# A change to a kernel

A Trainium2 kernel in Tile for eight cores. Each change is traced through the code before it is run; then its result is given, and at the end why.

## The inputs

From the reference program:

~~~python
D_MODEL = 1024
BATCH = 1
SEQ = 1024
DEPTH = 2
GRID_W = 64
CTX_LEN = 256
HEAD_DIM = 64
NA_HEADS = 6
NA_DIM = NA_HEADS * HEAD_DIM
NA_ROWS = 8
NA_COLS = 16
NA_QBLOCK = 16
NA_KSPAN = 32
HG_HEADS = 6
HG_DK = 64
HG_DV = 64
HG_DIM = HG_HEADS * HG_DV
HG_CHUNK = 64
CONV_DIM = 256
CONV_WIDTH = 3
MIX_DIM = NA_DIM + HG_DIM + CONV_DIM
N_EXPERTS = 16
EXPERT_DIM = 512
EC_CAPACITY_FACTOR = 2
ROPE_BASE = 10000.0
NORM_EPS = 1e-6
N_MOD = 6
kernel_name = 'hybrid_na_hgrn2_shortconv_ecmoe_dit'
_drawn_inputs = setup_float32
def setup_float32(seed: int = 0) -> dict:
    key = jax.random.key(0)
    ks = jax.random.split(key, 20)
    nrm = jax.random.normal
    d = D_MODEL
    in_cols = sum(_in_sizes())
    return {
        'x': nrm(ks[0], (BATCH, SEQ, d), jnp.float32),
        'c': nrm(ks[1], (BATCH, d), jnp.float32),
        'ctx': nrm(ks[2], (BATCH, CTX_LEN, d), jnp.float32),
        'c_ctx': nrm(ks[3], (d,), jnp.float32),
        'w_mod': nrm(ks[4], (DEPTH, d, N_MOD * d), jnp.float32) * (0.5 * d ** -0.5),
        'b_mod': 0.02 * nrm(ks[5], (DEPTH, N_MOD * d), jnp.float32),
        'norm1_w': 1.0 + 0.1 * nrm(ks[6], (DEPTH, d), jnp.float32),
        'w_in': nrm(ks[7], (DEPTH, d, in_cols), jnp.float32) * d ** -0.5,
        'na_q_norm': 1.0 + 0.1 * nrm(ks[8], (DEPTH, HEAD_DIM), jnp.float32),
        'na_k_norm': 1.0 + 0.1 * nrm(ks[9], (DEPTH, HEAD_DIM), jnp.float32),
        'na_rpb': 0.5 * nrm(ks[10], (DEPTH, NA_HEADS, 2 * NA_ROWS - 1, 2 * NA_COLS - 1), jnp.float32),
        'hg_lb_logits': nrm(ks[11], (2, DEPTH, HG_HEADS * HG_DK), jnp.float32),
        'hg_norm': 1.0 + 0.1 * nrm(ks[12], (DEPTH, HG_DV), jnp.float32),
        'conv_w': nrm(ks[13], (DEPTH, CONV_WIDTH, CONV_DIM), jnp.float32) * CONV_WIDTH ** -0.5,
        'w_out': nrm(ks[14], (DEPTH, MIX_DIM, d), jnp.float32) * MIX_DIM ** -0.5,
        'norm2_w': 1.0 + 0.1 * nrm(ks[15], (DEPTH, d), jnp.float32),
        'w_router': nrm(ks[16], (DEPTH, d, N_EXPERTS), jnp.float32) * d ** -0.5,
        'w_exp_gate': nrm(ks[17], (DEPTH, N_EXPERTS, d, EXPERT_DIM), jnp.float32) * d ** -0.5,
        'w_exp_up': nrm(ks[18], (DEPTH, N_EXPERTS, d, EXPERT_DIM), jnp.float32) * d ** -0.5,
        'w_exp_down': nrm(ks[19], (DEPTH, N_EXPERTS, EXPERT_DIM, d), jnp.float32) * EXPERT_DIM ** -0.5,
    }
def setup_float32(seed=0):
    import zlib
    import numpy as np
    out = dict(_drawn_inputs(seed))
    spreads = {}
    factors = {'ctx': 2.939, 'na_q_norm': 8.0, 'na_k_norm': 8.0, 'na_rpb': 6.267, 'hg_norm': 3.305}
    for name, (base, spread) in spreads.items():
        noise = np.random.default_rng([zlib.crc32(name.encode()), seed]).standard_normal(out[name].shape)
        drawn = base * np.exp(spread * noise) if base else spread * noise
        out[name] = jnp.asarray(drawn.astype(out[name].dtype))
    for name, factor in factors.items():
        out[name] = (out[name] * factor).astype(out[name].dtype)
    return out
def setup_inputs():
    return {k: jnp.asarray(v).astype(jnp.bfloat16) for k, v in setup_float32(0).items()}
~~~

## The kernel

This version passes the check below. Parts that the changes do not touch are left out, as marked.

~~~python
import numpy as np
import ml_dtypes
import concourse.bass as bass
from concourse import mybir
BF = mybir.dt.bfloat16
F32 = mybir.dt.float32
AF = mybir.ActivationFunctionType
ALU = mybir.AluOpType
AX = mybir.AxisListType
G8 = [list(range(8))]
T, C, TC = 128, 32, 160
RB = 4
NEG = -1e30
FMIN = float(np.exp(-9.0))
def _tap(nc, name, ap):
    pass
# ... lines 17 to 27 left out
def _tables():
    t = {}
    eye = np.eye(128, dtype=np.float32)
    rot = np.zeros((128, 128), np.float32)
# ... lines 32 to 35 left out
        rot[src, m] = -1.0 if blk % 2 == 0 else 1.0
    bones = np.kron(np.eye(2), np.ones((64, 64))).astype(np.float32) / 64.0
    mk = np.zeros((128, 2, 128), np.float32)
    s = np.arange(128)
    same = (s[:, None] // 32) == (s[None, :] // 32)
    mk[:, 0] = same & (s[:, None] <= s[None, :])
    mk[:, 1] = same & (s[:, None] >= s[None, :])
# ... lines 43 to 49 stand in the diff
    cnt = np.tile(128.0 * (7 - np.arange(8, dtype=np.float32)), (128, 1))
    t["cf"] = np.concatenate([eye, rot, cnt], axis=1)
    t["cbf"] = np.concatenate([t["cbf"], rst.astype(ml_dtypes.bfloat16)], axis=1)
    inv = 10000.0 ** (-np.arange(16, dtype=np.float32) / 16.0)
    pc = np.zeros((8, 128, 320 + 192), np.float32)
    nam = np.full((8, 128, 10, 64), NEG, np.float32)
    for c in range(8):
# ... lines 57 to 72 left out
        kb = min(max(c - 2, 0), 3)
        for q in range(128):
            r, col = 2 * c + q // 64, q % 64
            rs = min(max(r - 4, 0), 8)
# ... lines 77 to 83 stand in the diff
def kernel(tc, ins, outs):
    nc = tc.nc
    V, S, Gp, PE = nc.vector, nc.scalar, nc.gpsimd, nc.tensor
    tabs = {k: nc.inline_tensor(v, name="tab_" + k) for k, v in _tables().items()}
    pid = nc.partition_id()
    kb = (0xFE40 >> (pid * 2)) % 4
    def exch(items):
        with tc.collective(replica_groups=G8, shared_outs=[it[0] for it in items], sems=len(items)) as cc:
            incs = []
            for sem, (o, i, kind, pat) in zip(cc.sems, items):
                incs.append(cc.remote_dma_broadcast_einops(o, i, remote_sem=sem, **{kind: pat}))
            for sem, inc, it in zip(cc.sems, incs, items):
                cc.wait_inc(sem, inc, acquire=[it[0]])
    from contextlib import ExitStack
    es = ExitStack()
    with es:
        cp = es.enter_context(tc.sbuf_pool(name="cp", bufs=1))
        wp = es.enter_context(tc.sbuf_pool(name="wp", bufs=1))
        xp = es.enter_context(tc.sbuf_pool(name="xp", bufs=1))
        ps = es.enter_context(tc.psum_pool(name="ps", bufs=1))
        def b1(shape=(128, 512), dt=F32):
            return ps.tile(list(shape), dt, name="b1", tag="b1", bufs=4)
        def b2(shape=(128, 1024), dt=F32):
            return ps.tile(list(shape), dt, name="b2", tag="b2", bufs=2)
# ... lines 108 to 114 left out
        nam = cp.tile([128, 640], BF, name="nam")
# ... lines 116 to 119 left out
        eps = cp.tile([128, 1], F32, name="eps")
        bones1 = cp.tile([128, 1], BF, name="bones1")
        lb = cp.tile([128, 6], F32, name="lb")
        omlb = cp.tile([128, 6], F32, name="omlb")
        khat = cp.tile([128, 6, 4, 160], BF, name="khat")
        qbd = cp.tile([128, 6, 5, 4, 2, 8], BF, name="qbd")
# ... lines 126 to 131 stand in the diff
        identf, rot, rst = cf[:, 0:128], cf[:, 128:256], cbf[:, 2176:3136]
        cosT, sinT = pcs[:, 0:160], pcs[:, 160:320]
        segm = pcs[:, 320:512].rearrange("p (g d s) -> p g d s", g=2, d=6)
        rel1 = (0x02444468 >> (pid * 4)) % 16
        rp = nc.dram_tensor("rp", [2, 6, 26, 128], BF)
# ... lines 137 to 143 left out
        def load_mc(l, eng):
            mc = cp.tile([128, 2, 6, 8], F32, name="mc", tag="mc", bufs=2)
# ... lines 146 to 148 left out
        def ring(src, gate=None):
            w = wp.tile([128, 8, 384], BF, name="win", tag="win", bufs=RB)
            n = src.shape[2]
            if gate is not None:
                Gp.tensor_copy(w[0:1, 0, 0:1], gate)
            nc.sync.dma_start(out=w[:, :, 0:n], in_=src)
            return w
        def load_wm(l):
            v_ = ins["w_mod"][l].rearrange("(p k) n -> p k n", k=8)
            return [ring(v_[:, :, 384 * hf:384 * hf + 384]) for hf in range(2)]
        WORD = [1, 0, 2, 4, 5, 6, 3, 8, 9, 7]
        def load_win(l, gate=None, i0=0, i1=10, out=None):
            v_ = ins["w_in"][l].rearrange("(p k) n -> p k n", k=8)
            out = {} if out is None else out
            for i, ci in list(enumerate(WORD))[i0:i1]:
                out[ci] = ring(v_[:, :, ci * 384:(ci + 1) * 384], gate if i < RB else None)
            return out
        def load_wo(l):
            v_ = ins["w_out"][l].rearrange("(b p) n -> p b n", p=128)
# ... lines 168 to 186 left out
        with tc.manual_schedule(engines={ET.SP, ET.Activation, ET.DVE, ET.Pool, ET.PE}):
# ... lines 188 to 220 left out
            nc.scalar.dma_start(out=pcs[:], in_=tabs["pc"][bass.ds(pid, 1)].rearrange("a p f -> (a p) f"))
            nc.scalar.dma_start(out=rp[:].rearrange("l h r q -> (l h) (r q)"), in_=zt[:])
        load_win(0, None, RB, 10, wins[0])
        nc.scalar.dma_start(out=nam[:], in_=tabs["nam"][bass.ds(pid, 1)].rearrange("a p f -> (a p) f"))
        with nc.allow_non_contiguous_dma("small"):
# ... lines 226 to 231 stand in the diff
        V.tensor_tensor(lb[:], lb[:], omlb[:], ALU.add)
# ... lines 233 to 247 stand in the diff
                nc.scalar.dma_start(out=gr[:], in_=modd[l][0:1, lo:lo + 1024].to_broadcast([128, 1024]))
                if last:
                    return gr, None
# ... lines 251 to 272 stand in the diff
            with tc.sbuf_pool(name="ap%d" % l, bufs=1, reuse_waits="tile") as ap:
# ... lines 274 to 287 stand in the diff
                        ss = ap.tile([128, 1], F32, name="ss", tag="ss", bufs=2)
                        S.activation(xn[0:np_], xt[:], AF.Square, accum_out=ss[0:np_])
                        rstd_(ss[0:np_], ss[0:np_], 1.0 / 1024)
                        V.tensor_scalar(xn[0:np_], xt[:], ss[0:np_], None, ALU.mult)
                    for kk in range(2):
                        pt = b1()
# ... lines 294 to 296 left out
                        for k4 in range(4):
                            k = kk * 4 + k4
                            src = pt[:, k4 * np_:(k4 + 1) * np_]
                            dst = outs_[:, k, col0:col0 + np_]
# ... lines 301 to 309 left out
                def pfeat(ci, out):
                    w = wins[l][ci]
                    for b in range(3):
                        for k in range(8):
                            PE.matmul(out[:, b * 160:(b + 1) * 160], lhsT=w[:, k, b * 128:(b + 1) * 128], rhs=hT[:, k, :], start=(k == 0), stop=(k == 7), skip_group_check=True)
                def ptok(ci):
                    w = wins[l][ci]
                    pl, pc_ = b1(), b1()
                    for k in range(8):
                        PE.matmul(pl[:, 0:384], lhsT=hT[:, k, 0:128], rhs=w[:, k, :], start=(k == 0), stop=(k == 7))
# ... lines 320 to 325 stand in the diff
                    p = b1()
                    pfeat(ci, p)
                    S.activation(raw[:, 3 * n:3 * n + 3].rearrange("p b t -> p (b t)"), p[:, 0:480], AF.Copy)
                    S.activation(sq[:, 3 * n:3 * n + 3].rearrange("p b t -> p (b t)"), p[:, 0:480], AF.Square)
                pms, prt = b2(), b2()
                for n in (1, 0):
                    PE.matmul(pms[:, n * 512:n * 512 + 480], lhsT=bones, rhs=sq[:, 3 * n:3 * n + 3], start=True, stop=True)
                    PE.matmul(prt[:, n * 512:n * 512 + 480], lhsT=rw[:, n], rhs=raw[:, 3 * n:3 * n + 3], start=True, stop=True)
                rs = ap.tile([128, 2, 480], F32, name="rs", tag="f960", bufs=4)
# ... lines 335 to 341 stand in the diff
                qkT = ap.tile([128, 6, 160], BF, name="qkT")
                V.tensor_tensor(qkT[:].rearrange("p b t -> p (b t)"), t2[:].rearrange("p n b t -> p (n b t)"), rs[:].rearrange("p n f -> p (n f)"), ALU.mult)
                _tap(nc, "qkT%d" % l, qkT[:])
                pl, pc_ = ptok(2)
                v_l = ap.tile([128, 384], BF, name="v_l", tag="v_l")
                v_c = ap.tile([32, 384], BF, name="v_c", tag="v_c")
                S.activation(v_l[:], pl[:, 0:384], AF.Copy)
                V.tensor_copy(v_c[:], pc_[0:32, 0:384])
                kall = ap.tile([128, 3, 1024], BF, name="kall", tag="k6", bufs=2)
                kct = ap.tile([128, 3, 256], BF, name="kct")
                vall = ap.tile([128, 8, 384], BF, name="vall", tag="k6", bufs=2)
                vcd = nc.dram_tensor("vcd%d" % l, [256, 384], BF)
                exch([
                    (kall[:], qkT[:, 3:6, 0:128], "repeat", "R p b t -> S p b (R t)"),
                    (kct[:], qkT[:, 3:6, 128:160], "repeat", "R p b t -> S p b (R t)"),
                    (vcd[:], v_c[:], "repeat", "R p f -> S (R p) f"),
                    (vall[:], v_l[:], "repeat", "R p f -> S p R f"),
# ... lines 359 to 389 stand in the diff
                S.activation(i_l[:], pl[:, 0:384], AF.Copy)
                S.activation(i_c[:], pc_[0:32, 0:384], AF.Copy)
                for c in range(4):
                    Gp.tensor_copy(vbd[32 * c:32 * c + 32, :, c], i_l[32 * c:32 * c + 32, :].rearrange("p (h v) -> p h v", h=6))
                ph = b1()
                pfeat(3, ph)
                hq = ap.tile([128, 480], BF, name="hq")
# ... lines 397 to 441 stand in the diff
                Gp.tensor_tensor(v32(xi, 1), tot[1].to_broadcast([128, 15, 32]), v32(ee, 1), ALU.subtract)
                qin = ap.tile([128, 960], BF, name="qin")
                kbr = ap.tile([128, 960], BF, name="kbr", tag="h960", bufs=2)
                S.activation(qin[:, 0:480], pp[:, 0:480], AF.Exp)
                S.activation(qin[:, 480:960], xi[:, 480:960], AF.Exp)
# ... lines 447 to 463 left out
                S.activation(pcl[:], pcl[:], AF.Exp)
                qc = ap.tile([128, 6, 4, 32], BF, name="qc")
                Gp.tensor_tensor(qc[:], qin[:].rearrange("p (d c s) -> p d c s", d=6, c=5)[:, :, 0:4], pcl[:].unsqueeze(3).to_broadcast([128, 6, 4, 32]), ALU.mult)
                ptl = b1((128, 6, 128), BF)
                ptc = b1((32, 6, 128), BF)
# ... lines 469 to 476 stand in the diff
                for d2 in range(3):
                    pkv = b1()
                    for dd in range(2):
                        d_ = 2 * d2 + dd
                        for hh in range(2):
# ... lines 482 to 500 left out
                kvall = [ap.tile([128, 8, 6, 64], BF, name="kva%d" % g_, tag="k6", bufs=2) for g_ in range(2)]
# ... lines 502 to 515 left out
                bg = ap.tile([128, 2, 160], BF, name="bg")
                S.activation(u_s[:].rearrange("p b t -> p (b t)"), pb_[:, 160:480], AF.Copy)
                S.activation(bg[:].rearrange("p b t -> p (b t)"), pa[:, 0:320], AF.Copy)
                for b, src in ((0, pa[:, 320:480]), (1, pb_[:, 0:160])):
                    V.tensor_tensor(zp[:, b, 1:129], src[:, 0:128], u_s[:, b, 0:128], ALU.mult)
                    V.tensor_tensor(zp[:, b, 131:163], src[:, 128:160], u_s[:, b, 128:160], ALU.mult)
                zs = ap.tile([128, 2, 4], BF, name="zs")
                for i, col in enumerate((1, 128, 131, 162)):
# ... lines 524 to 551 stand in the diff
                    for dd in range(2):
                        d_ = 2 * d2 + dd
# ... lines 554 to 558 left out
                if not last:
                    pscc = b1()
                    for d_ in range(6):
                        o4 = pscc[0:32, d_ * 64:d_ * 64 + 64].rearrange("p (h b t) -> p h b t", h=2, b=4)
                        for b in range(4):
                            PE.matmul(o4[:, :, b], lhsT=khat[:, d_, b, 128:160], rhs=qbd[:, d_, 4, b], start=True, stop=True, skip_group_check=True)
# ... lines 565 to 570 stand in the diff
                        q3 = slice(3 * d_, 3 * d_ + 3)
                        for g_, pos in ((0, pl_), (1, pc2)):
# ... lines 573 to 589 left out
                    for d_ in range(2):
                        q3 = slice(3 * d_, 3 * d_ + 3)
                        plan = ((0, 8 if d_ == 0 else 0), (1, 0 if d_ == 0 else 8)) if tg == 0 else ((1, 0 if d_ == 0 else 8),)
                        for gi, (g_, pos) in enumerate(plan):
                            wk = ap.tile([128, 8, 3, 64], BF, name="wk", tag="f960", bufs=4)
                            eng = V if gi == 0 else Gp
# ... lines 596 to 598 left out
                    sc = ap.tile([128, 6, 64], BF, name="sc%d" % tg, tag="v_l" if tg == 0 else "sc1")
                    S.activation(sc[:].rearrange("p d v -> p (d v)"), pst[:, 0:384], AF.Copy)
                    return sc
                sc_l = core_state(0)
# ... lines 603 to 609 stand in the diff
                    pr, hh = h // 2, h % 2
                    rr = slice(64 * hh, 64 * hh + 64)
                    oc = slice(pr * 64, pr * 64 + 64)
# ... lines 613 to 637 left out
                for np_, p, mx, gs in outs_o:
# ... lines 639 to 641 left out
                    for hh in range(2):
                        S.activation(yv[:, hh], p[hh][0:np_, 0:192].rearrange("p (h v) -> p h v", h=3), AF.Square)
                    ms = ap.tile([128, 6], F32, name="ms", tag="ms", bufs=2)
                    V.tensor_reduce(ms[0:np_], y2, AX.X, ALU.add)
                    rstd_(ms[0:np_], ms[0:np_], 1.0 / 64)
# ... lines 647 to 680 stand in the diff
                _tap(nc, "mixk%d" % l, mixk[:])
                if not last:
                    pco = b1()
                    for hs in ((0, 1, 2, 3), (4, 5)):
                        n_ = len(hs) * 32
                        sp = b1()
                        for i, h in enumerate(hs):
                            pr, hh = h // 2, h % 2
                            rr = slice(64 * hh, 64 * hh + 64)
                            PE.matmul(sp[32 * i:32 * i + 32, 0:256], lhsT=qkT[rr, pr, 128:160], rhs=kct[rr, pr], start=True, stop=True, skip_group_check=True, tile_position=(64 * hh, 32 * i))
                        nm = ap.tile([128, 1], F32, name="nmc", tag="nm", bufs=3)
                        V.tensor_reduce(nm[0:n_], sp[0:n_, 0:256], AX.X, ALU.max)
                        V.tensor_scalar(nm[0:n_], nm[0:n_], -0.125, None, ALU.mult)
                        pb = ap.tile([128, 256], BF, name="pbc", tag="pbc", bufs=2)
# ... lines 695 to 726 left out
            with tc.sbuf_pool(name="ep%d" % l, bufs=1, reuse_waits="tile") as ap:
# ... lines 728 to 804 left out
                    at = ap.tile([16, 128], F32, name="at", tag="at", bufs=2)
# ... lines 806 to 954 left out
~~~

## The check

Each version is built for the chip and then run in the instruction-level simulator with its race detector on. The run must end, and the outputs must be finite and agree with the reference within bounds. A version can fail by a data race, a semaphore race, a deadlock, NaN or inf, wrong values, a read of memory that it has not written, or a refusal by the build. The simulator fills memory that was never written with NaN and refuses most reads of bytes that still belong to an earlier tile. Tile gives a tile its slot at its first write; tiles of one tag take their slots in the order in which the code first writes them, while other ready work may be reordered; a deadlock over slots is found when the kernel is built. The race detector takes semaphore waits and drains, with what follows from them, as order. Queue order serves between TensorE's matmuls and transposes, except in the row-tile case below; on another engine it does not order a compute instruction's write after an earlier compute instruction's read, whatever the distance. It also counts as data races, when nothing orders them, two engines on one PSUM bank and 32-partition quadrant, reads included; two matmuls from different row tiles of one tiling mode into one bank and quadrant; and two Pool instructions in which different Q7 cores both read or both write the same 16 partitions, the cores being counted from each operand's start partition. A wait on an engine's compute instruction covers its earlier compute instructions. Most reads of SBUF or PSUM bytes last written under another tensor's name are refused, padding included.

## Change 1, to the kernel above

~~~diff
--- before.py
+++ after.py
@@ -43,7 +43,7 @@
     gm = np.repeat(mk, 6, axis=1)
     iota = np.tile(np.arange(128, dtype=np.float32), (128, 1))
     thr = np.where(s[None, :] < s[:, None], -1e-37, 0.0).astype(np.float32)
-    flip = np.kron(np.eye(2), np.eye(64)[::-1]).astype(np.float32)
+    flip = 8.0 * np.kron(np.eye(2), np.eye(64)[::-1]).astype(np.float32)
     t["cbf"] = np.concatenate([eye, bones, gm.reshape(128, -1), iota, thr, flip], axis=1).astype(ml_dtypes.bfloat16)
     rst = np.ones((128, 960), np.float32)
     rst[:, ::32] = 0
@@ -77,7 +77,7 @@
             w0 = min(max(col - 8, 0), 48)
             for j in range(10):
                 if rs <= 2 * kb + j < rs + 8:
-                    nam[c, q // 64 * 64 + 63 - q % 64, j, w0:w0 + 16] = 0
+                    nam[c, q, j, w0:w0 + 16] = 0
     t["pc"] = pc
     t["nam"] = nam.reshape(8, 128, 640).astype(ml_dtypes.bfloat16)
     return t
@@ -126,6 +126,12 @@
         vbd = cp.tile([128, 6, 4, 64], BF, name="vbd")
         zp = cp.tile([128, 2, 164], BF, name="zp")
         zed = cp.tile([128, 10, 8], BF, name="zed")
+        nw = cp.tile([128, 2, 2, 8], BF, name="nw")
+        qkw = cp.tile([128, 2, 2], BF, name="qkw")
+        cw_ = cp.tile([128, 2, 3, 2], BF, name="cw")
+        hgw2 = cp.tile([128, 128], BF, name="hgw2")
+        rws = cp.tile([128, 2, 2, 128], F32, name="rws")
+        cosws = cp.tile([128, 2, 2, 160], F32, name="cosws")
         identb, bones = cbf[:, 0:128], cbf[:, 128:256]
         gmask = cbf[:, 256:256 + 1536]
         iota, thr, flip = cbf[:, 1792:1920], cbf[:, 1920:2048], cbf[:, 2048:2176]
@@ -226,6 +232,20 @@
             for d_ in range(2):
                 for l in range(2):
                     nc.scalar.dma_start(out=lg[:, d_, l], in_=ins["hg_lb_logits"][d_, l].rearrange("(b p) -> p b", p=128))
+            for l in range(2):
+                nc.scalar.dma_start(out=nw[:, l, 0], in_=ins["norm1_w"][l].rearrange("(p k) -> p k", k=8))
+                nc.scalar.dma_start(out=nw[:, l, 1], in_=ins["norm2_w"][l].rearrange("(p k) -> p k", k=8))
+                for n, nm in enumerate(("na_q_norm", "na_k_norm")):
+                    for hf in range(2):
+                        nc.scalar.dma_start(out=qkw[64 * hf:64 * hf + 64, l, n:n + 1], in_=ins[nm][l].unsqueeze(1))
+                for j in range(3):
+                    nc.scalar.dma_start(out=cw_[:, l, j], in_=ins["conv_w"][l, j].rearrange("(b p) -> p b", p=128))
+        nc.scalar.dma_start(out=hgw2[:], in_=ins["hg_norm"][:].rearrange("l v -> (l v)").unsqueeze(0).to_broadcast([128, 128]))
+        V.tensor_scalar(hgw2[:], hgw2[:], 0.5, None, ALU.mult)
+        for l in range(2):
+            for n in range(2):
+                V.tensor_scalar(rws[:, l, n], rot, qkw[:, l, n:n + 1], None, ALU.mult)
+                V.tensor_scalar(cosws[:, l, n], cosT, qkw[:, l, n:n + 1], None, ALU.mult)
         V.tensor_tensor(lbd[:].rearrange("p (d b) -> p d b", d=2), lg[:, :, 1], lg[:, :, 0], ALU.subtract)
         sigmoid_(lb[:], lbd[:])
         V.tensor_scalar(omlb[:], lb[:], -0.5, 0.5, ALU.mult, ALU.add)
@@ -233,15 +253,11 @@
         for l in range(2):
             last = l == 1
             nt = T if last else TC
-            lp = es.enter_context(tc.sbuf_pool(name="lp%d" % l, bufs=1)) if False else None
             mc = mcs[l]
-            nw = cp.tile([128, 2, 8], BF, name="nw")
-            nc.scalar.dma_start(out=nw[:, 0], in_=ins["norm1_w"][l].rearrange("(p k) -> p k", k=8))
-            nc.scalar.dma_start(out=nw[:, 1], in_=ins["norm2_w"][l].rearrange("(p k) -> p k", k=8))
             aco = cp.tile([128, 2, 2, 8], F32, name="aco")
             for n in range(2):
                 for v in range(2):
-                    V.scalar_tensor_tensor(aco[:, n, v], mc[:, v, 3 * n + 1], 1.0, nw[:, n], ALU.add, ALU.mult)
+                    V.scalar_tensor_tensor(aco[:, n, v], mc[:, v, 3 * n + 1], 1.0, nw[:, l, n], ALU.add, ALU.mult)
             def gate_rows(pool, n):
                 lo = 2048 + 3072 * n
                 gr = pool.tile([128, 1024], F32, name="gr", tag="r4", bufs=2)
@@ -251,22 +267,7 @@
                 grc = pool.tile([32, 1024], F32, name="grc", tag="r4", bufs=2)
                 nc.scalar.dma_start(out=grc[:], in_=modd[l][1:2, lo:lo + 1024].to_broadcast([32, 1024]))
                 return gr, grc
-            qkw = cp.tile([128, 2], BF, name="qkw")
-            cw = cp.tile([128, 3, 2], BF, name="cw")
-            with nc.allow_non_contiguous_dma("small"):
-                for n, nm in enumerate(("na_q_norm", "na_k_norm")):
-                    for hf in range(2):
-                        nc.scalar.dma_start(out=qkw[64 * hf:64 * hf + 64, n:n + 1], in_=ins[nm][l].unsqueeze(1))
-                for j in range(3):
-                    nc.scalar.dma_start(out=cw[:, j], in_=ins["conv_w"][l, j].rearrange("(b p) -> p b", p=128))
-            hgw = cp.tile([128, 64], BF, name="hgw")
-            nc.scalar.dma_start(out=hgw[:], in_=ins["hg_norm"][l:l + 1, :].to_broadcast([128, 64]))
-            Gp.tensor_scalar(hgw[:], hgw[:], 0.5, None, ALU.mult)
-            rw = cp.tile([128, 2, 128], F32, name="rw")
-            cosw = cp.tile([128, 2, 160], F32, name="cosw")
-            for n in range(2):
-                V.tensor_scalar(rw[:, n], rot, qkw[:, n:n + 1], None, ALU.mult)
-                V.tensor_scalar(cosw[:, n], cosT, qkw[:, n:n + 1], None, ALU.mult)
+            rw, cosw, cw, hgw = rws[:, l], cosws[:, l], cw_[:, l], hgw2[:, 64 * l:64 * l + 64]
             ex, exd = [], []
             for e in range(2):
                 ex.append((xp.tile([128, 8, 512], BF, name="wg%d" % e, tag="wg%d" % e), xp.tile([128, 8, 512], BF, name="wu%d" % e, tag="wu%d" % e)))
@@ -274,14 +275,12 @@
                 wos = load_wo(l)
                 if not last:
                     wm1 = load_wm(1)
-                bias = ap.tile([128, 6, 640], BF, name="bias")
-                for h3 in range(2):
-                    toe = ap.tile([128, 3, 640], BF, name="toe", tag="X")
-                    for hf in range(2):
-                        for hi in range(3):
-                            v_ = bass.AP(rp[:].tensor, (6 * l + 3 * h3 + hi) * 26 * 128, [[1, 64], [128, 26], [1, 64]])
-                            nc.sync.dma_start(out=toe[64 * hf:64 * hf + 64, hi].rearrange("p (j q) -> p j q", j=10), in_=v_[:, bass.ds(rel1 + (1 - hf), 10), :])
-                    V.scalar_tensor_tensor(bias[:, 3 * h3:3 * h3 + 3], toe[:], 8.0, nam[:].unsqueeze(1).to_broadcast([128, 3, 640]), ALU.mult, ALU.add)
+                toe = ap.tile([128, 6, 640], BF, name="toe")
+                def load_toe():
+                    for h in range(6):
+                        for hf in range(2):
+                            v_ = bass.AP(rp[:].tensor, (6 * l + h) * 26 * 128, [[1, 64], [128, 26], [1, 64]])
+                            nc.sync.dma_start(out=toe[64 * hf:64 * hf + 64, h].rearrange("p (j q) -> p j q", j=10), in_=v_[:, bass.ds(rel1 + (1 - hf), 10), :])
                 def norm_T(xt, np_, col0, n, v, outs_, xn=None):
                     if xn is None:
                         xn = ap.tile([128, 1024], F32, name="xn", tag="r4", bufs=2)
@@ -320,6 +319,28 @@
                     for k in range(8):
                         PE.matmul(pc_[0:32, 0:384], lhsT=hT[:, k, 128:160], rhs=w[:, k, :], start=(k == 0), stop=(k == 7))
                     return pl, pc_
+                pz = b2()
+                pfeat(4, pz[:, 0:512])
+                pfeat(5, pz[:, 512:1024])
+                zz = pz[:].rearrange("p (d f) -> p d f", d=2)[:, :, 0:480]
+                gl = ap.tile([128, 960], F32, name="gl", tag="f960", bufs=4)
+                sg = ap.tile([128, 960], F32, name="sg", tag="f960", bufs=4)
+                S.activation(sg[:].rearrange("p (d f) -> p d f", d=2), zz, AF.Tanh, scale=0.5)
+                kk_ = ap.tile([128, 960], BF, name="kk", tag="kk")
+                if l == 0:
+                    V.tensor_scalar(sg[:], sg[:], 0.5, 0.5, ALU.mult, ALU.add)
+                else:
+                    for d_ in range(6):
+                        V.tensor_scalar(sg[:, d_ * 160:(d_ + 1) * 160], sg[:, d_ * 160:(d_ + 1) * 160], omlb[:, d_:d_ + 1], lb[:, d_:d_ + 1], ALU.mult, ALU.add)
+                V.tensor_scalar(gl[:], sg[:], FMIN, None, ALU.max)
+                S.activation(gl[:], gl[:], AF.Ln)
+                Gp.tensor_scalar(kk_[:], sg[:], -1.0, 1.0, ALU.mult, ALU.add)
+                pp = ap.tile([128, 960], F32, name="pp", tag="f960", bufs=4)
+                V.tensor_tensor_scan(pp[:], rst, gl[:], 0.0, ALU.mult, ALU.add)
+                ee = ap.tile([128, 960], F32, name="ee", tag="f960", bufs=4)
+                V.tensor_tensor(ee[:, 480:960], pp[:, 480:960], gl[:, 480:960], ALU.subtract)
+                V.tensor_tensor(ee[:, 0:480:8], pp[:, 0:480:8], gl[:, 0:480:8], ALU.subtract)
+                _tap(nc, "pp%d" % l, pp[:])
                 raw = ap.tile([128, 6, 160], F32, name="raw", tag="f960", bufs=4)
                 sq = ap.tile([128, 6, 160], BF, name="sq", tag="h960", bufs=2)
                 for n, ci in ((1, 1), (0, 0)):
@@ -335,7 +356,7 @@
                 S.activation(rs[:], pms[:].rearrange("p (n f) -> p n f", n=2)[:, :, 0:480], AF.Ln, bias=eps[:])
                 S.activation(rs[:], rs[:], AF.Exp, scale=-0.5)
                 t2 = ap.tile([128, 2, 3, 160], F32, name="t2", tag="f960", bufs=4)
-                Gp.tensor_tensor(raw[:].rearrange("p (n b) t -> p n b t", n=2), raw[:].rearrange("p (n b) t -> p n b t", n=2), cosw[:].unsqueeze(2).to_broadcast([128, 2, 3, 160]), ALU.mult)
+                Gp.tensor_tensor(raw[:].rearrange("p (n b) t -> p n b t", n=2), raw[:].rearrange("p (n b) t -> p n b t", n=2), cosw.unsqueeze(2).to_broadcast([128, 2, 3, 160]), ALU.mult)
                 for n in range(2):
                     V.tensor_tensor(t2[:, n], prt[:, n * 512:n * 512 + 480].rearrange("p (b t) -> p b t", b=3), sinT.unsqueeze(1).to_broadcast([128, 3, 160]), ALU.mult)
                 V.tensor_tensor(t2[:].rearrange("p n b t -> p (n b t)"), t2[:].rearrange("p n b t -> p (n b t)"), raw[:].rearrange("p b t -> p (b t)"), ALU.add)
@@ -359,31 +380,6 @@
                 ])
                 vct = ap.tile([128, 2, 384], BF, name="vct")
                 nc.gpsimd.dma_start(out=vct[:], in_=vcd[:].rearrange("(j p) f -> p j f", p=128))
-                kwin = ap.tile([128, 3, 640], BF, name="kwin")
-                vwin = ap.tile([128, 5, 384], BF, name="vwin")
-                V.tensor_copy(kwin[:], kall[:, :, bass.ds(kb * 128, 640)])
-                V.tensor_copy(vwin[:], vall[:, bass.ds(kb, 5), :])
-                pz = b2()
-                pfeat(4, pz[:, 0:512])
-                pfeat(5, pz[:, 512:1024])
-                zz = pz[:].rearrange("p (d f) -> p d f", d=2)[:, :, 0:480]
-                gl = ap.tile([128, 960], F32, name="gl", tag="f960", bufs=4)
-                sg = ap.tile([128, 960], F32, name="sg", tag="f960", bufs=4)
-                S.activation(sg[:].rearrange("p (d f) -> p d f", d=2), zz, AF.Tanh, scale=0.5)
-                kk_ = ap.tile([128, 960], BF, name="kk", tag="kk")
-                if l == 0:
-                    V.tensor_scalar(sg[:], sg[:], 0.5, 0.5, ALU.mult, ALU.add)
-                else:
-                    for d_ in range(6):
-                        V.tensor_scalar(sg[:, d_ * 160:(d_ + 1) * 160], sg[:, d_ * 160:(d_ + 1) * 160], omlb[:, d_:d_ + 1], lb[:, d_:d_ + 1], ALU.mult, ALU.add)
-                V.tensor_scalar(gl[:], sg[:], FMIN, None, ALU.max)
-                S.activation(gl[:], gl[:], AF.Ln)
-                Gp.tensor_scalar(kk_[:], sg[:], -1.0, 1.0, ALU.mult, ALU.add)
-                pp = ap.tile([128, 960], F32, name="pp", tag="f960", bufs=4)
-                V.tensor_tensor_scan(pp[:], rst, gl[:], 0.0, ALU.mult, ALU.add)
-                ee = ap.tile([128, 960], F32, name="ee", tag="f960", bufs=4)
-                Gp.tensor_tensor(ee[:], pp[:], gl[:], ALU.subtract)
-                _tap(nc, "pp%d" % l, pp[:])
                 pl, pc_ = ptok(6)
                 i_l = ap.tile([128, 384], BF, name="i_l")
                 i_c = ap.tile([32, 384], BF, name="i_c")
@@ -397,45 +393,6 @@
                 S.activation(hq[:], ph[:, 0:480], AF.Copy, scale=0.125)
                 def v32(t_, d_):
                     return t_[:, 480 * d_:480 * d_ + 480].rearrange("p (c s) -> p c s", s=32)
-                k4 = kk_[:].rearrange("p (d c s) -> p d c s", d=6, c=5)
-                for d_ in range(2):
-                    X = ap.tile([128, 1200], F32, name="X", tag="X")
-                    Y = ap.tile([128, 1200], BF, name="Y", tag="Y")
-                    o_ = 0
-                    regs = []
-                    for b in range(4):
-                        n = 8 * (b + 1) if d_ == 0 else 32 - 8 * b
-                        dst = X[:, o_:o_ + 15 * n].rearrange("p (c s) -> p c s", s=n)
-                        eng = Gp if b % 2 else V
-                        if d_ == 0:
-                            ref = v32(ee, 0)[:, :, 8 * b:8 * b + 1].to_broadcast([128, 15, n])
-                            eng.tensor_tensor(dst, ref, v32(pp, 0)[:, :, 0:n], ALU.subtract)
-                            k0 = 0
-                        else:
-                            ref = v32(pp, 1)[:, :, 8 * b + 7:8 * b + 8].to_broadcast([128, 15, n])
-                            eng.tensor_tensor(dst, v32(ee, 1)[:, :, 8 * b:32], ref, ALU.subtract)
-                            k0 = 8 * b
-                        regs.append((b, n, o_, k0))
-                        o_ += 15 * n
-                    S.activation(Y[:], X[:], AF.Exp)
-                    for b, n, o_, k0 in regs:
-                        eng = Gp if b % 2 == 0 else V
-                        eng.tensor_tensor(
-                            khat[:, 3 * d_:3 * d_ + 3, b].rearrange("p d (c s) -> p d c s", c=5)[:, :, :, k0:k0 + n],
-                            Y[:, o_:o_ + 15 * n].rearrange("p (d c s) -> p d c s", d=3, c=5),
-                            k4[:, 3 * d_:3 * d_ + 3, :, k0:k0 + n], ALU.mult)
-                xq = ap.tile([128, 960], F32, name="xq", tag="f960", bufs=4)
-                v8 = lambda t_, d_: t_[:, 480 * d_:480 * d_ + 480].rearrange("p (c s) -> p c s", s=8)
-                V.tensor_tensor(v8(xq, 0), v8(pp, 0), v8(ee, 0)[:, :, 0:1].to_broadcast([128, 60, 8]), ALU.subtract)
-                V.tensor_tensor(v8(xq, 1), v8(pp, 1)[:, :, 7:8].to_broadcast([128, 60, 8]), v8(ee, 1), ALU.subtract)
-                qe = ap.tile([128, 960], BF, name="qe", tag="h960", bufs=2)
-                S.activation(qe[:], xq[:], AF.Exp)
-                for hh in range(2):
-                    r = slice(64 * hh, 64 * hh + 64)
-                    V.tensor_tensor(
-                        qbd[r].rearrange("p d c b h t -> p (d c b) h t")[:, :, hh].rearrange("p (d q) t -> p d q t", d=2),
-                        qe[r].rearrange("p (d q t) -> p d q t", d=2, t=8),
-                        hq[r].rearrange("p (q t) -> p q t", t=8).unsqueeze(1).to_broadcast([64, 2, 60, 8]), ALU.mult)
                 tot = [v32(pp, d_)[:, :, 31:32] for d_ in range(2)]
                 xi = ap.tile([128, 960], F32, name="xi", tag="f960", bufs=4)
                 V.tensor_tensor(v32(xi, 0), tot[0].to_broadcast([128, 15, 32]), v32(pp, 0), ALU.subtract)
@@ -469,8 +426,8 @@
                 for d_ in range(6):
                     PE.transpose(ptl[:, d_], kbr[:, d_ * 160:d_ * 160 + 128], identb)
                     PE.transpose(ptc[0:32, d_], kbr[:, d_ * 160 + 128:d_ * 160 + 160], identb)
-                kl = ap.tile([128, 6, 128], BF, name="kl")
-                kc = ap.tile([32, 6, 128], BF, name="kc")
+                kl = ap.tile([128, 6, 128], BF, name="kl", tag="kl")
+                kc = ap.tile([32, 6, 128], BF, name="kc", tag="kc")
                 V.tensor_copy(kl[:], ptl[:])
                 S.activation(kc[:], ptc[0:32], AF.Copy)
                 kv = ap.tile([128, 6, 4, 64], F32, name="kv", tag="k6", bufs=2)
@@ -524,28 +481,55 @@
                     Gp.tensor_copy(zs[:, :, i], zp[:, :, col])
                 zrcv = ap.tile([128, 8, 8], BF, name="zrcv")
                 exch([(zrcv[:], zs[:].rearrange("p b i -> p (b i)"), "repeat", "R p f -> S p R f")])
-                V.tensor_copy(zed[:, 1:9], zrcv[:])
-                zsel = ap.tile([128, 3, 2, 4], BF, name="zsel")
-                V.tensor_copy(zsel[:], zed[:, bass.ds(pid, 3)].rearrange("p r (b i) -> p r b i", b=2))
-                for i, (col, sl_, e_) in enumerate(((0, 0, 1), (129, 2, 0), (130, 0, 3), (163, 2, 2))):
-                    Gp.tensor_copy(zp[:, :, col], zsel[:, sl_, :, e_])
-                mixT = ap.tile([128, 8, 160], BF, name="mixT")
-                for b in range(2):
-                    ya = ap.tile([128, 162], F32, name="ya", tag="ya", bufs=2)
-                    V.tensor_scalar(ya[:], zp[:, b, 1:163], cw[:, 1, b:b + 1], None, ALU.mult)
-                    V.scalar_tensor_tensor(ya[:], zp[:, b, 0:162], cw[:, 0, b:b + 1], ya[:], ALU.mult, ALU.add)
-                    V.scalar_tensor_tensor(ya[:], zp[:, b, 2:164], cw[:, 2, b:b + 1], ya[:], ALU.mult, ALU.add)
-                    V.tensor_tensor(mixT[:, 6 + b, 0:128], ya[:, 0:128], bg[:, b, 0:128], ALU.mult)
-                    V.tensor_tensor(mixT[:, 6 + b, 128:160], ya[:, 130:162], bg[:, b, 128:160], ALU.mult)
                 pl, pc_ = ptok(7)
                 gsil = []
                 for np_, p in ((128, pl), (32, pc_)) if not last else ((128, pl),):
                     sgm = ap.tile([128, 384], F32, name="sgm", tag="sgm", bufs=2)
                     S.activation(sgm[0:np_], p[0:np_, 0:384], AF.Tanh, scale=0.5)
                     V.scalar_tensor_tensor(sgm[0:np_], sgm[0:np_], 1.0, p[0:np_, 0:384], ALU.add, ALU.mult)
-                    gs = ap.tile([128, 6, 64], F32, name="gs%d" % np_, tag="gs%d" % np_)
+                    gs = ap.tile([128, 6, 64], F32, name="gs%d" % np_, tag="kl" if np_ == 128 else "gs32")
                     Gp.tensor_tensor(gs[0:np_], sgm[0:np_].rearrange("p (h v) -> p h v", h=6), hgw[0:np_].unsqueeze(1).to_broadcast([np_, 6, 64]), ALU.mult)
                     gsil.append(gs)
+                load_toe()
+                k4 = kk_[:].rearrange("p (d c s) -> p d c s", d=6, c=5)
+                for d_ in range(2):
+                    X = ap.tile([128, 1200], F32, name="X", tag="X")
+                    Y = ap.tile([128, 1200], BF, name="Y", tag="Y")
+                    o_ = 0
+                    regs = []
+                    for b in range(4):
+                        n = 8 * (b + 1) if d_ == 0 else 32 - 8 * b
+                        dst = X[:, o_:o_ + 15 * n].rearrange("p (c s) -> p c s", s=n)
+                        eng = Gp if b % 2 else V
+                        if d_ == 0:
+                            ref = v32(ee, 0)[:, :, 8 * b:8 * b + 1].to_broadcast([128, 15, n])
+                            eng.tensor_tensor(dst, ref, v32(pp, 0)[:, :, 0:n], ALU.subtract)
+                            k0 = 0
+                        else:
+                            ref = v32(pp, 1)[:, :, 8 * b + 7:8 * b + 8].to_broadcast([128, 15, n])
+                            eng.tensor_tensor(dst, v32(ee, 1)[:, :, 8 * b:32], ref, ALU.subtract)
+                            k0 = 8 * b
+                        regs.append((b, n, o_, k0))
+                        o_ += 15 * n
+                    S.activation(Y[:], X[:], AF.Exp)
+                    for b, n, o_, k0 in regs:
+                        eng = Gp if b % 2 == 0 else V
+                        eng.tensor_tensor(
+                            khat[:, 3 * d_:3 * d_ + 3, b].rearrange("p d (c s) -> p d c s", c=5)[:, :, :, k0:k0 + n],
+                            Y[:, o_:o_ + 15 * n].rearrange("p (d c s) -> p d c s", d=3, c=5),
+                            k4[:, 3 * d_:3 * d_ + 3, :, k0:k0 + n], ALU.mult)
+                xq = ap.tile([128, 960], F32, name="xq", tag="f960", bufs=4)
+                v8 = lambda t_, d_: t_[:, 480 * d_:480 * d_ + 480].rearrange("p (c s) -> p c s", s=8)
+                V.tensor_tensor(v8(xq, 0), v8(pp, 0), v8(ee, 0)[:, :, 0:1].to_broadcast([128, 60, 8]), ALU.subtract)
+                V.tensor_tensor(v8(xq, 1), v8(pp, 1)[:, :, 7:8].to_broadcast([128, 60, 8]), v8(ee, 1), ALU.subtract)
+                qe = ap.tile([128, 960], BF, name="qe", tag="h960", bufs=2)
+                S.activation(qe[:], xq[:], AF.Exp)
+                for hh in range(2):
+                    r = slice(64 * hh, 64 * hh + 64)
+                    V.tensor_tensor(
+                        qbd[r].rearrange("p d c b h t -> p (d c b) h t")[:, :, hh].rearrange("p (d q) t -> p d q t", d=2),
+                        qe[r].rearrange("p (d q t) -> p d q t", d=2, t=8),
+                        hq[r].rearrange("p (q t) -> p q t", t=8).unsqueeze(1).to_broadcast([64, 2, 60, 8]), ALU.mult)
                 ptb = ap.tile([128, 6, 2, 128], BF, name="ptb")
                 for d2 in range(3):
                     pscr = b1()
@@ -565,6 +549,41 @@
                     ptcc_ = ap.tile([32, 384], BF, name="ptcc", tag="v_c")
                     ptcc = ptcc_[:].rearrange("p (d t) -> p d t", t=32)
                     V.tensor_tensor(ptcc, pscc[0:32, 0:384].rearrange("p (d t) -> p d t", t=32), gmask[0:32].rearrange("p (d t) -> p d t", t=128)[:, :, 0:32], ALU.mult)
+                kwin = ap.tile([128, 3, 640], BF, name="kwin")
+                vwin = ap.tile([128, 5, 384], BF, name="vwin")
+                Gp.tensor_copy(kwin[:], kall[:, :, bass.ds(kb * 128, 640)])
+                V.tensor_copy(vwin[:], vall[:, bass.ds(kb, 5), :])
+                pno = b1()
+                sums = ap.tile([128, 6], F32, name="sums")
+                def na_head(h):
+                    pr, hh = h // 2, h % 2
+                    rr = slice(64 * hh, 64 * hh + 64)
+                    sp = b2()
+                    q_ = qkT[rr, pr, 0:128]
+                    PE.matmul(sp[:, 0:512], lhsT=q_, rhs=kwin[rr, pr, 0:512], start=True, stop=False, skip_group_check=True)
+                    PE.matmul(sp[:, 512:640], lhsT=q_, rhs=kwin[rr, pr, 512:640], start=True, stop=False, skip_group_check=True)
+                    for n0, n1 in ((0, 512), (512, 640)):
+                        PE.matmul(sp[:, n0:n1], lhsT=flip, rhs=toe[:, h, n0:n1], start=False, stop=False, skip_group_check=True)
+                        PE.matmul(sp[:, n0:n1], lhsT=identb, rhs=nam[:, n0:n1], start=False, stop=True, skip_group_check=True)
+                    PE.matmul(sp[:, 640:896], lhsT=q_, rhs=kct[rr, pr], start=True, stop=True, skip_group_check=True)
+                    nm = ap.tile([128, 1], F32, name="nm", tag="nm", bufs=3)
+                    mx_i = V.tensor_reduce(nm[:], sp[:, 0:896], AX.X, ALU.max)
+                    V.tensor_scalar(nm[:], nm[:], -0.125, None, ALU.mult)
+                    pb = ap.tile([128, 896], BF, name="pb", tag="pb", bufs=2)
+                    S.activation(pb[:], sp[:, 0:896], AF.Exp, scale=0.125, bias=nm[:], accum_out=sums[:, h:h + 1])
+                    ptp = b1((128, 7, 128), BF)
+                    for j in range(7):
+                        PE.transpose(ptp[:, j], pb[:, j * 128:(j + 1) * 128], identb)
+                    pt = ap.tile([128, 7, 128], BF, name="pt", tag="pt", bufs=2)
+                    if h % 2:
+                        V.tensor_copy(pt[:], ptp[:])
+                    else:
+                        S.activation(pt[:], ptp[:], AF.Copy)
+                    for j in range(7):
+                        vv = vwin[:, j, h * 64:h * 64 + 64] if j < 5 else vct[:, j - 5, h * 64:h * 64 + 64]
+                        PE.matmul(pno[:, h * 64:h * 64 + 64], lhsT=pt[:, j], rhs=vv, start=(j == 0), stop=(j == 6), skip_group_check=True)
+                for h in range(3):
+                    last_na = na_head(h)
                 def core_state(tg):
                     wl = ap.tile([128, 6, 16], F32, name="wl", tag="wl", bufs=2)
                     for d_, (pl_, pc2) in ((0, (8, 0)), (1, (0, 8))):
@@ -603,7 +622,7 @@
                 _tap(nc, "sc%d" % l, sc_l[:])
                 sc_c = core_state(1) if not last else None
                 mixk = ap.tile([128, 768], BF, name="mixk", tag="summ")
-                mixc = ap.tile([32, 768], BF, name="mixc")
+                mixc = ap.tile([32, 768], BF, name="mixc", tag="kc")
                 po = [b1(), b1()]
                 for h in range(6):
                     hc = slice(h * 64, h * 64 + 64)
@@ -647,34 +666,21 @@
                     for hh in range(2):
                         V.tensor_tensor(yv[:, hh], p[hh][0:np_, 0:192].rearrange("p (h v) -> p h v", h=3), ms[0:np_, hh::2].unsqueeze(2).to_broadcast([np_, 3, 64]), ALU.mult)
                     V.tensor_tensor(mx[0:np_, 384:768].rearrange("p (h v) -> p h v", h=6), y2, gs[0:np_], ALU.mult)
-                pno = b1()
-                sums = ap.tile([128, 6], F32, name="sums")
-                for h in range(6):
-                    pr, hh = h // 2, h % 2
-                    rr = slice(64 * hh, 64 * hh + 64)
-                    sp = b2()
-                    q_ = qkT[rr, pr, 0:128]
-                    PE.matmul(sp[:, 0:512], lhsT=q_, rhs=kwin[rr, pr, 0:512], start=True, stop=False, skip_group_check=True)
-                    PE.matmul(sp[:, 512:640], lhsT=q_, rhs=kwin[rr, pr, 512:640], start=True, stop=False, skip_group_check=True)
-                    PE.matmul(sp[:, 0:512], lhsT=flip, rhs=bias[:, h, 0:512], start=False, stop=True, skip_group_check=True)
-                    PE.matmul(sp[:, 512:640], lhsT=flip, rhs=bias[:, h, 512:640], start=False, stop=True, skip_group_check=True)
-                    PE.matmul(sp[:, 640:896], lhsT=q_, rhs=kct[rr, pr], start=True, stop=True, skip_group_check=True)
-                    nm = ap.tile([128, 1], F32, name="nm", tag="nm", bufs=3)
-                    V.tensor_reduce(nm[:], sp[:, 0:896], AX.X, ALU.max)
-                    V.tensor_scalar(nm[:], nm[:], -0.125, None, ALU.mult)
-                    pb = ap.tile([128, 896], BF, name="pb", tag="pb", bufs=2)
-                    S.activation(pb[:], sp[:, 0:896], AF.Exp, scale=0.125, bias=nm[:], accum_out=sums[:, h:h + 1])
-                    ptp = b1((128, 7, 128), BF)
-                    for j in range(7):
-                        PE.transpose(ptp[:, j], pb[:, j * 128:(j + 1) * 128], identb)
-                    pt = ap.tile([128, 7, 128], BF, name="pt", tag="pt", bufs=2)
-                    if h % 2:
-                        V.tensor_copy(pt[:], ptp[:])
-                    else:
-                        S.activation(pt[:], ptp[:], AF.Copy)
-                    for j in range(7):
-                        vv = vwin[:, j, h * 64:h * 64 + 64] if j < 5 else vct[:, j - 5, h * 64:h * 64 + 64]
-                        PE.matmul(pno[:, h * 64:h * 64 + 64], lhsT=pt[:, j], rhs=vv, start=(j == 0), stop=(j == 6), skip_group_check=True)
+                V.tensor_copy(zed[:, 1:9], zrcv[:])
+                zsel = ap.tile([128, 3, 2, 4], BF, name="zsel")
+                V.tensor_copy(zsel[:], zed[:, bass.ds(pid, 3)].rearrange("p r (b i) -> p r b i", b=2))
+                for i, (col, sl_, e_) in enumerate(((0, 0, 1), (129, 2, 0), (130, 0, 3), (163, 2, 2))):
+                    Gp.tensor_copy(zp[:, :, col], zsel[:, sl_, :, e_])
+                mixT = ap.tile([128, 8, 160], BF, name="mixT")
+                for b in range(2):
+                    ya = ap.tile([128, 162], F32, name="ya", tag="ya", bufs=2)
+                    V.tensor_scalar(ya[:], zp[:, b, 1:163], cw[:, 1, b:b + 1], None, ALU.mult)
+                    V.scalar_tensor_tensor(ya[:], zp[:, b, 0:162], cw[:, 0, b:b + 1], ya[:], ALU.mult, ALU.add)
+                    V.scalar_tensor_tensor(ya[:], zp[:, b, 2:164], cw[:, 2, b:b + 1], ya[:], ALU.mult, ALU.add)
+                    V.tensor_tensor(mixT[:, 6 + b, 0:128], ya[:, 0:128], bg[:, b, 0:128], ALU.mult)
+                    V.tensor_tensor(mixT[:, 6 + b, 128:160], ya[:, 130:162], bg[:, b, 128:160], ALU.mult)
+                for h in range(3, 6):
+                    na_head(h)
                 rsm = ap.tile([128, 6], F32, name="rsm")
                 V.reciprocal(rsm[:], sums[:])
                 V.tensor_tensor(mixk[:, 0:384].rearrange("p (h v) -> p h v", h=6), pno[:, 0:384].rearrange("p (h v) -> p h v", h=6), rsm[:].unsqueeze(2).to_broadcast([128, 6, 64]), ALU.mult)
~~~

### Trace

1. The diff, in order.
 - `flip` is scaled by 8; the `nam` table is stored unflipped in `_tables`.
 - `cp` gains `nw`, `qkw`, `cw_`, `hgw2`, `rws`, `cosws` for both layers, loaded and scaled before the layer loop; the per-layer copies go.
 - `aco` reads `nw[:, l, n]`; `rw, cosw, cw, hgw` become views.
 - `bias` and the `toe` of tag `X` go; one `toe` [128, 6, 640] is filled by `load_toe()` later.
 - The forget-gate block (`pz`, `gl`, `sg`, `kk_`, `pp`, `ee`) moves ahead of the q/k block (`raw`, `sq`, `rs`, `t2`); all of the float tiles use tag `f960`, bufs=4. `ee` is written only in part.
 - `cosw[:]` becomes `cosw`.
 - `kwin`/`vwin` copies move later, and the `kwin` copy goes to Pool.
 - The `X`/`Y`/`khat`/`xq`/`qe`/`qbd` block moves after the `zrcv` exchange and the `gsil` block.
 - `kl`/`gs128` share tag `kl`; `kc`/`mixc` share tag `kc`.
 - Heads 0 to 2 run before `core_state`, heads 3 to 5 after the `outs_o` loop and the convolution block; `pno` (tag `b1`) is live longer.

2. The bias arithmetic. Formerly `bias` was 8·toe + nam with nam rows reversed inside each 64, and `flip` undid the reversal. Now `lhsT=flip, rhs=toe[:, h, n0:n1]` gives 8·toe reversed, and `lhsT=identb, rhs=nam[:, n0:n1]` adds nam unreversed. `flip` is symmetric, and 8 is exact in bfloat16. Both new matmuls accumulate with start=False on bytes opened by the q·k matmul with start=True in the same bank; 0:512 is one bank and 512:640 the next. The later `sp[:, 640:896]` matmul has start=True in that second bank. It clears the bank's written bits, but the 512:640 group is already closed with stop=True and nothing accumulates there afterwards, so its data stays. The rows agree.

3. The hoisted weights. `nw`, `qkw` and `cw_` are filled by DMAs per layer; `hgw2` gets 2·64 = 128 values broadcast to all partitions, and 64·l selects a layer. `rws[:, l, n]` scales `rot` for each l, n. `rw[:, n]` indexes a [128, 2, 128] view, and `cosw.unsqueeze(2)` fits a [128, 2, 160] view. Every byte has its writer under the new name. The DVE multiply of `hgw2` follows its DMA through the tile dependency.

4. Partial `ee`. Writers: columns 480 to 959 in full, and `ee[:, 0:480:8]`, that is 0, 8, 16, ..., 472. Readers of the first half: `v32(ee, 0)[:, :, 8 * b:8 * b + 1]`, columns 32c + 8b, for c=0,b=0 column 0, for c=7,b=2 column 240, for c=14,b=3 column 472; and `v8(ee, 0)[:, :, 0:1]`, columns 8q. All are multiples of 8. Readers of the second half see full data. Lines 447 to 463 are left out, and any reader there cannot be judged. Among printed readers this closes.

5. Tag `f960`: are four slots enough in the new order? The tag covers, in order of first write in the new code:
 - `sg`, by `S.activation(sg[:]..., AF.Tanh, scale=0.5)`: slot 1.
 - `gl`, by `V.tensor_scalar(gl[:], sg[:], FMIN, None, ALU.max)`: slot 2.
 - `pp`, by the scan: slot 3.
 - `ee`, by the first subtract: slot 4.
 - `raw`, by the `AF.Copy` activation out of `pfeat`: needs a fifth tile. `sg` has its last reader in `Gp.tensor_scalar(kk_[:], sg[:], ...)`, which is earlier, so slot 1 comes free.
 - `rs`, by `S.activation(rs[:], pms..., AF.Ln, bias=eps[:])`: `gl` has its last reader in the `ee[:, 0:480:8]` subtract, also earlier, so slot 2 comes free.
 - `t2`, by `V.tensor_tensor(t2[:, n], prt..., sinT..., ALU.mult)`: needs a further slot.

6. Who holds the four slots when `t2` is first written?
 - Slot 1, `raw`: its last reader is `V.tensor_tensor(t2..., t2..., raw..., ALU.add)`, which needs `t2` written first.
 - Slot 2, `rs`: its last reader is the `qkT` multiply `V.tensor_tensor(qkT..., t2..., rs..., ALU.mult)`, which also needs `t2`.
 - Slot 3, `pp`: read by `tot`/`xi`, `S.activation(qin[:, 0:480], pp[:, 0:480], AF.Exp)`, the `X` loop and `xq`, all further down.
 - Slot 4, `ee`: read by `Gp.tensor_tensor(v32(xi, 1), ...)`, the `X` loop and `xq`, all further down.
 Five tiles, `pp`, `ee`, `raw`, `rs`, `t2`, must be live together, against bufs=4.

7. Could reordering release `pp` or `ee` before `t2`? The readers `V.tensor_tensor(v8(xq, 0), v8(pp, 0), ...)` and the one for direction 1 write `xq`, itself of tag `f960`. Tiles of one tag are first written in code order, so `xq`, as `xi` before it, cannot take a slot before `t2` has one. `pp` and `ee` are released only after these reads. Thus `t2` waits for `pp` or `ee`, these wait for `xq`, and `xq` waits for `t2`. Independently, the block is inside `manual_schedule` over all five engines, and the readers stand after `t2` on DVE.

8. Is the count consistent with the passing order? There `raw`, `rs`, `t2` came first and died at `qkT`; then `sg`, `gl`, `pp`, `ee` took slots, `sg` and `gl` died, and `xq` and `xi` joined `pp` and `ee`, at most four live. Four fits the old order and is one short for the new one. The declaration of every tile in step 5 prints `bufs=4`, and no left-out line sits between the gate block and `qkT` that could drop `pp` or `ee`.

9. Remaining tags, briefly. Tag `h960`, bufs=2: `sq` dies at the `pms` matmuls, then `kbr` and `qe` follow; enough. Tag `kl`: `kl` ends at the `pkv` products, before `gs128` is written; 6·128·2 = 1536 bytes against 6·64·4 = 1536. Tag `kc`: `kc` and `mixc` both take 1536 bytes. Tag `k6`, bufs=2: `kall` and `vall` are now read by `kwin`/`vwin` only after `kv` and two `kva` tiles of the same tag are first written. `kv` is the third tile and needs the slot of `kall` or `vall`, whose only printed readers, `Gp.tensor_copy(kwin[:], ...)` and `V.tensor_copy(vwin[:], ...)`, now stand after `khat` and the `pscc` block.

10. Does `k6` form a cycle too? `kv` gets its slot once `kwin` or `vwin` has been copied. Those copies depend only on the first exchange, so a free scheduler could run them early, but in code order DVE and Pool reach them after `exch` of `zrcv` and after work that follows `kv`. With order kept under `manual_schedule`, this is a second cycle, met later than `t2`. Its exact form depends on lines 482 to 515, left out.

11. Space: `bias` (7680 bytes) gives way to `toe` (7680), tag `X` stays at 1200·4 = 4800 bytes, `cp` grows by roughly 2.5 KiB, and the shared tags return 3 KiB in `ap`. The growth is small and the total cannot be formed.

12. Weighing. The `f960` cycle holds on every schedule: `t2` needs a fifth slot while `pp` and `ee` are held for later readers, and `raw` and `rs` for readers of `t2`. It is met in layer 0, when slots are assigned during the build, before any data could be wrong. The `k6` order is a second fault of the same kind. The forecast is a deadlock over slots.

Verdict before the run: it deadlocks (chance of passing: 3 in 100).

### Result

The version deadlocked.

~~~text
concourse.bass_interp.DeadlockException: Deadlock detected!
Tile t2_459 (needed by I-461, InstTensorTensor from kernel.py::361) is waiting for a slot of tag 'f960' of pool 'ap0' (bufs=4); all of that tag's slots are held by ee_391, pp_389, raw_394, rs_456.
Tile win_286 (needed by I-287, InstDMACopy from kernel.py::160) is waiting for a slot of tag 'win' (without tag= or offset=, a tile's tag is its name) of pool 'wp' (bufs=4); all of that tag's slots are held by win_228, win_230, win_232, win_284.
If the tiles on a line above must be live at the same time, raise bufs= for their tag or give some of them another tag.
Core 0, ins I-289, InstDMACopy from kernel.py::160 deadlocked waiting for instruction I-287, InstDMACopy from kernel.py::160 to start in instruction I-289
Core 0, ins I-291, InstDMACopy from kernel.py::160 deadlocked waiting for instruction I-289, InstDMACopy from kernel.py::160 to start in instruction I-291
Core 0, ins I-462, InstTensorTensor from kernel.py::361 deadlocked waiting for instruction I-461, InstTensorTensor from kernel.py::361 to start in instruction I-462
Core 0, ins I-463, InstTensorTensor from kernel.py::362 deadlocked waiting for instruction I-462, InstTensorTensor from kernel.py::361 to complete in instruction I-463
Core 0, ins I-463, InstTensorTensor from kernel.py::362 deadlocked waiting for instruction I-461, InstTensorTensor from kernel.py::361 to complete in instruction I-463
Core 0, ins I-465, InstTensorTensor from kernel.py::364 deadlocked waiting for instruction I-462, InstTensorTensor from kernel.py::361 to complete in instruction I-465
Core 0, ins I-465, InstTensorTensor from kernel.py::364 deadlocked waiting for instruction I-461, InstTensorTensor from kernel.py::361 to complete in instruction I-465
Core 0, ins I-465, InstTensorTensor from kernel.py::364 deadlocked waiting for instruction I-463, InstTensorTensor from kernel.py::362 to complete in instruction I-465
[cut]
~~~

## Why change 1 failed

Another version passed the same check. Against the failing version:

~~~diff
--- before.py
+++ after.py
@@ -162,7 +162,7 @@
         def load_wm(l):
             v_ = ins["w_mod"][l].rearrange("(p k) n -> p k n", k=8)
             return [ring(v_[:, :, 384 * hf:384 * hf + 384]) for hf in range(2)]
-        WORD = [1, 0, 2, 4, 5, 6, 3, 8, 9, 7]
+        WORD = [4, 5, 1, 0, 2, 6, 3, 8, 9, 7]
         def load_win(l, gate=None, i0=0, i1=10, out=None):
             v_ = ins["w_in"][l].rearrange("(p k) n -> p k n", k=8)
             out = {} if out is None else out
@@ -275,12 +275,13 @@
                 wos = load_wo(l)
                 if not last:
                     wm1 = load_wm(1)
-                toe = ap.tile([128, 6, 640], BF, name="toe")
                 def load_toe():
+                    toe = ap.tile([128, 6, 640], BF, name="toe", tag="toe")
                     for h in range(6):
                         for hf in range(2):
                             v_ = bass.AP(rp[:].tensor, (6 * l + h) * 26 * 128, [[1, 64], [128, 26], [1, 64]])
                             nc.sync.dma_start(out=toe[64 * hf:64 * hf + 64, h].rearrange("p (j q) -> p j q", j=10), in_=v_[:, bass.ds(rel1 + (1 - hf), 10), :])
+                    return toe
                 def norm_T(xt, np_, col0, n, v, outs_, xn=None):
                     if xn is None:
                         xn = ap.tile([128, 1024], F32, name="xn", tag="r4", bufs=2)
@@ -341,27 +342,31 @@
                 V.tensor_tensor(ee[:, 480:960], pp[:, 480:960], gl[:, 480:960], ALU.subtract)
                 V.tensor_tensor(ee[:, 0:480:8], pp[:, 0:480:8], gl[:, 0:480:8], ALU.subtract)
                 _tap(nc, "pp%d" % l, pp[:])
-                raw = ap.tile([128, 6, 160], F32, name="raw", tag="f960", bufs=4)
-                sq = ap.tile([128, 6, 160], BF, name="sq", tag="h960", bufs=2)
-                for n, ci in ((1, 1), (0, 0)):
+                qkf = ap.tile([128, 4, 480], F32, name="qkf", tag="toe")
+                sq = ap.tile([128, 2, 480], BF, name="sq", tag="h960", bufs=2)
+                rs = ap.tile([128, 2, 480], F32, name="rs", tag="X")
+                qkT = ap.tile([128, 6, 160], BF, name="qkT")
+                v3 = lambda a: a.rearrange("p (b t) -> p b t", b=3)
+                def qk_part(n, ci):
+                    raw, t2 = qkf[:, 2 * n], qkf[:, 2 * n + 1]
                     p = b1()
                     pfeat(ci, p)
-                    S.activation(raw[:, 3 * n:3 * n + 3].rearrange("p b t -> p (b t)"), p[:, 0:480], AF.Copy)
-                    S.activation(sq[:, 3 * n:3 * n + 3].rearrange("p b t -> p (b t)"), p[:, 0:480], AF.Square)
-                pms, prt = b2(), b2()
-                for n in (1, 0):
-                    PE.matmul(pms[:, n * 512:n * 512 + 480], lhsT=bones, rhs=sq[:, 3 * n:3 * n + 3], start=True, stop=True)
-                    PE.matmul(prt[:, n * 512:n * 512 + 480], lhsT=rw[:, n], rhs=raw[:, 3 * n:3 * n + 3], start=True, stop=True)
-                rs = ap.tile([128, 2, 480], F32, name="rs", tag="f960", bufs=4)
-                S.activation(rs[:], pms[:].rearrange("p (n f) -> p n f", n=2)[:, :, 0:480], AF.Ln, bias=eps[:])
-                S.activation(rs[:], rs[:], AF.Exp, scale=-0.5)
-                t2 = ap.tile([128, 2, 3, 160], F32, name="t2", tag="f960", bufs=4)
-                Gp.tensor_tensor(raw[:].rearrange("p (n b) t -> p n b t", n=2), raw[:].rearrange("p (n b) t -> p n b t", n=2), cosw.unsqueeze(2).to_broadcast([128, 2, 3, 160]), ALU.mult)
-                for n in range(2):
-                    V.tensor_tensor(t2[:, n], prt[:, n * 512:n * 512 + 480].rearrange("p (b t) -> p b t", b=3), sinT.unsqueeze(1).to_broadcast([128, 3, 160]), ALU.mult)
-                V.tensor_tensor(t2[:].rearrange("p n b t -> p (n b t)"), t2[:].rearrange("p n b t -> p (n b t)"), raw[:].rearrange("p b t -> p (b t)"), ALU.add)
-                qkT = ap.tile([128, 6, 160], BF, name="qkT")
-                V.tensor_tensor(qkT[:].rearrange("p b t -> p (b t)"), t2[:].rearrange("p n b t -> p (n b t)"), rs[:].rearrange("p n f -> p (n f)"), ALU.mult)
+                    S.activation(raw, p[:, 0:480], AF.Copy)
+                    S.activation(sq[:, n], p[:, 0:480], AF.Square)
+                    pms, prt = b1(), b1()
+                    PE.matmul(pms[:, 0:480], lhsT=bones, rhs=sq[:, n], start=True, stop=True)
+                    PE.matmul(prt[:, 0:480], lhsT=rw[:, n], rhs=raw, start=True, stop=True)
+                    S.activation(rs[:, n], pms[:, 0:480], AF.Ln, bias=eps[:])
+                    Gp.tensor_tensor(v3(raw), v3(raw), cosw[:, n].unsqueeze(1).to_broadcast([128, 3, 160]), ALU.mult)
+                    V.tensor_tensor(v3(t2), v3(prt[:, 0:480]), sinT.unsqueeze(1).to_broadcast([128, 3, 160]), ALU.mult)
+                    V.tensor_tensor(t2, t2, raw, ALU.add)
+                def qk_fin(n):
+                    S.activation(rs[:, n], rs[:, n], AF.Exp, scale=-0.5)
+                    V.tensor_tensor(qkT[:, 3 * n:3 * n + 3].rearrange("p b t -> p (b t)"), qkf[:, 2 * n + 1], rs[:, n], ALU.mult)
+                qk_part(1, 1)
+                qk_part(0, 0)
+                qk_fin(1)
+                qk_fin(0)
                 _tap(nc, "qkT%d" % l, qkT[:])
                 pl, pc_ = ptok(2)
                 v_l = ap.tile([128, 384], BF, name="v_l", tag="v_l")
@@ -490,7 +495,7 @@
                     gs = ap.tile([128, 6, 64], F32, name="gs%d" % np_, tag="kl" if np_ == 128 else "gs32")
                     Gp.tensor_tensor(gs[0:np_], sgm[0:np_].rearrange("p (h v) -> p h v", h=6), hgw[0:np_].unsqueeze(1).to_broadcast([np_, 6, 64]), ALU.mult)
                     gsil.append(gs)
-                load_toe()
+                toe = load_toe()
                 k4 = kk_[:].rearrange("p (d c s) -> p d c s", d=6, c=5)
                 for d_ in range(2):
                     X = ap.tile([128, 1200], F32, name="X", tag="X")
~~~

The cause is the new order of first writes under tag `f960` with `bufs=4`. The gate block moved ahead, so `sg`, `gl`, `pp`, `ee` take the four slots. `sg` dies at `kk_` and `gl` at the `ee` subtracts, which lets `raw` and `rs` in. `t2` then needs a fifth slot. `raw` and `rs` are freed only by `V.tensor_tensor(t2..., raw...)` and the `qkT` multiply, both of which need `t2`. `pp` and `ee` are read by the `xi` and `xq` subtracts, whose outputs share the tag and come after `t2` in code order. The message lists those four holders: ee_391, pp_389, raw_394, rs_456.

The deciding rule, that one tag's tiles are first written in code order, comes from the check's text.

The repair takes the q/k tiles off `f960`: `qkf` holds `raw` and `t2` under tag `toe`, and `rs` uses tag `X`. `load_toe()` now makes its tile under tag `toe` as well. This is a cure.

The message also names `win_286`, waiting for tag `win`. The old `WORD` streams 4 and 5 after 1, 0, 2, while the gate block now uses them first; the repair puts 4 and 5 first. Whether this alone would deadlock is not run, and the message does not say which readers kept those slots.

In the kernel before the change, the last readers of `raw`, `rs` and `t2`, up to the `qkT` multiply, stood before the writes of `pp` and `ee` in code order, and none of them needed a later tile of the tag.

On a chip. The build stops while the instructions are being ordered, so no program exists and nothing reaches a chip.

The trace in hindsight. The forecast was right. Steps 5 to 7 decided it, and the four holders match the trace's exactly.

Step 12 is false in "The `k6` order is a second fault of the same kind": the passing version keeps the `kwin`/`vwin` copies after `kv` and the `kva` tiles, with `k6` still at two buffers, and builds. Step 10 made that cycle conditional on kept order and leaned on left-out lines. Step 7 is false in "the block is inside `manual_schedule` over all five engines", and step 10 rests on the same belief: the printed `load_win(0, None, RB, 10, wins[0])` and the layer loop are indented level with `with tc.manual_schedule(...)`, so they stand outside it. The `f960` cycle does not need that remark, since the order of first writes within the tag closes it.

The message's second line, the `win` ring, was never considered; the trace did not compare `WORD` with the new order of `pfeat` calls.

The sizes recount: 7680, 4800 and 1536 bytes hold, and the `cp` growth is 2480 bytes before padding. The partial `ee` doubt settles in its favour, since the passing version keeps it.

To carry over. When a block moves ahead of another that shares its slot tag, recount the live tiles in the new order of first writes, including those whose readers come later through the same tag. Also compare the load order of any streaming ring with the new order of use.
